# Start-up path reworked: conditioning row broadcast by the tensor engine into two PSUM banks, first sum of squares moved to the vector engine, and vector work reordered in the feed-forward loops

A Trainium2 kernel in raw Bass, reviewed for correctness before it was run.

## The reference

~~~python
import jax, jax.numpy as jnp
from jax import lax
import numpy as np
D_MODEL = 1024
BATCH = 1
SEQ = 512
DEPTH = 2
CHUNK = 64
Q_BLOCK = 128
N_MIXERS = 3
D_FF = 2816
EPS = 1e-6
A_HEADS = 8
A_KV_HEADS = 2
A_GROUP = A_HEADS // A_KV_HEADS
A_HEAD_DIM = 128
IDX_HEADS = 8
IDX_DIM = 64
TOPK_MAX = 256
A_SIZES = (A_HEADS * A_HEAD_DIM, A_KV_HEADS * A_HEAD_DIM, A_KV_HEADS * A_HEAD_DIM, IDX_HEADS * IDX_DIM, IDX_DIM, IDX_HEADS)
B_HEADS = 8
B_HEAD_DIM = 128
B_SIZES = (B_HEADS * B_HEAD_DIM, B_HEADS * B_HEAD_DIM, B_HEADS * B_HEAD_DIM, B_HEADS, B_HEADS * B_HEAD_DIM)
C_HEADS = 4
C_KEY_DIM = D_MODEL // 2
C_VAL_DIM = D_MODEL
C_HK = C_KEY_DIM // C_HEADS
C_HV = C_VAL_DIM // C_HEADS
C_GATE_RANK = 16
C_GATE_TAU = 16.0
C_SIZES = (C_KEY_DIM, C_KEY_DIM, C_VAL_DIM, C_VAL_DIM, C_GATE_RANK)
N_A = len(range(0, DEPTH, N_MIXERS))
N_B = len(range(1, DEPTH, N_MIXERS))
N_C = len(range(2, DEPTH, N_MIXERS))
kernel_name = "hybrid_dsa_fox_gla_macaron_adaln"
def split_cols(a, sizes):
    return jnp.split(a, list(np.cumsum(sizes[:-1])), axis=-1)
def rms_norm(x, gain=None):
    xf = x.astype(jnp.float32)
    y = xf * lax.rsqrt(jnp.mean(xf * xf, axis=-1, keepdims=True) + EPS)
    if gain is not None:
        y = y * gain.astype(jnp.float32)
    return y.astype(x.dtype)
def modulate(h, shift, scale):
    return h * (1 + scale[:, None, :]) + shift[:, None, :]
def swiglu(h, w_gu, w_down):
    g, u = jnp.split(h @ w_gu, 2, axis=-1)
    return (jax.nn.silu(g) * u) @ w_down
def to_blocks(a, nb):
    return jnp.moveaxis(a.reshape(a.shape[0], nb, Q_BLOCK, *a.shape[2:]), 1, 0)
def from_blocks(o):
    o = jnp.moveaxis(o, 0, 1)
    return o.reshape(o.shape[0], o.shape[1] * o.shape[2], *o.shape[3:])
def dsa_mixer(h, w_in, q_gain, k_gain, w_out):
    B, S, _ = h.shape
    q, k, v, iq, ik, iw = split_cols(h @ w_in, A_SIZES)
    q = rms_norm(q.reshape(B, S, A_KV_HEADS, A_GROUP, A_HEAD_DIM), q_gain)
    k = rms_norm(k.reshape(B, S, A_KV_HEADS, A_HEAD_DIM), k_gain)
    v = v.reshape(B, S, A_KV_HEADS, A_HEAD_DIM)
    iq = iq.reshape(B, S, IDX_HEADS, IDX_DIM)
    iw = iw * (IDX_HEADS ** -0.5 * IDX_DIM ** -0.5)
    topk = min(TOPK_MAX, S // 4)
    nb = S // Q_BLOCK
    key_pos = jnp.arange(S)
    scale = A_HEAD_DIM ** -0.5
    def block(args):
        qb, iqb, iwb, blk = args
        q_pos = blk * Q_BLOCK + jnp.arange(Q_BLOCK)
        limit = (q_pos // CHUNK + 1) * CHUNK
        admissible = key_pos[None, :] < limit[:, None]
        dots = jax.nn.relu(jnp.einsum('bqhd,bsd->bqhs', iqb, ik))
        score = jnp.einsum('bqh,bqhs->bqs', iwb, dots).astype(jnp.float32)
        score = jnp.where(admissible[None], score, -jnp.inf)
        _, idx = lax.top_k(score, topk)
        valid = idx < limit[None, :, None]
        k_sel = jax.vmap(lambda kb, ib: kb[ib])(k, idx)
        v_sel = jax.vmap(lambda vb, ib: vb[ib])(v, idx)
        logits = jnp.einsum('bqgrd,bqkgd->bqgrk', qb, k_sel).astype(jnp.float32) * scale
        logits = jnp.where(valid[:, :, None, None, :], logits, -jnp.inf)
        p = jax.nn.softmax(logits, axis=-1).astype(v.dtype)
        return jnp.einsum('bqgrk,bqkgd->bqgrd', p, v_sel)
    o = lax.map(block, (to_blocks(q, nb), to_blocks(iq, nb), to_blocks(iw, nb), jnp.arange(nb)))
    return from_blocks(o).reshape(B, S, A_HEADS * A_HEAD_DIM) @ w_out
def fox_mixer(h, w_in, f_bias, q_gain, k_gain, w_out):
    B, S, _ = h.shape
    q, k, v, fz, g = split_cols(h @ w_in, B_SIZES)
    q = rms_norm(q.reshape(B, S, B_HEADS, B_HEAD_DIM), q_gain)
    k = rms_norm(k.reshape(B, S, B_HEADS, B_HEAD_DIM), k_gain)
    v = v.reshape(B, S, B_HEADS, B_HEAD_DIM)
    log_f = jax.nn.log_sigmoid((fz + f_bias).astype(jnp.float32))
    cum = jnp.cumsum(log_f, axis=1)
    cum_keys = jnp.transpose(cum, (0, 2, 1))[:, :, None, :]
    nb = S // Q_BLOCK
    key_pos = jnp.arange(S)
    scale = B_HEAD_DIM ** -0.5
    def block(args):
        qb, cumb, blk = args
        q_pos = blk * Q_BLOCK + jnp.arange(Q_BLOCK)
        causal = key_pos[None, :] <= q_pos[:, None]
        logits = (jnp.einsum('bqhd,bshd->bhqs', qb, k).astype(jnp.float32) * scale
                  + jnp.transpose(cumb, (0, 2, 1))[..., None] - cum_keys)
        logits = jnp.where(causal[None, None], logits, -jnp.inf)
        p = jax.nn.softmax(logits, axis=-1).astype(v.dtype)
        return jnp.einsum('bhqs,bshd->bqhd', p, v)
    o = lax.map(block, (to_blocks(q, nb), to_blocks(cum, nb), jnp.arange(nb)))
    o = from_blocks(o).reshape(B, S, B_HEADS * B_HEAD_DIM)
    return (o * jax.nn.sigmoid(g)) @ w_out
def gla_mixer(h, w_in, w_gate_up, b_gate, o_gain, w_out):
    B, S, _ = h.shape
    q, k, v, r, a_low = split_cols(h @ w_in, C_SIZES)
    log_a = jax.nn.log_sigmoid((a_low @ w_gate_up + b_gate).astype(jnp.float32)) / C_GATE_TAU
    n = S // CHUNK
    def chunks(a, d):
        return jnp.transpose(a.astype(jnp.float32).reshape(B, n, CHUNK, C_HEADS, d), (1, 0, 3, 2, 4))
    qc_all = chunks(q, C_HK) * (C_HK ** -0.5)
    kc_all = chunks(k, C_HK)
    vc_all = chunks(v, C_HV)
    la_all = chunks(log_a, C_HK)
    tri = jnp.tril(jnp.ones((CHUNK, CHUNK), dtype=bool))
    def step(state, inp):
        qc, kc, vc, lac = inp
        b = jnp.cumsum(lac, axis=2)
        diff = b[:, :, :, None, :] - b[:, :, None, :, :]
        decay = jnp.exp(jnp.where(tri[None, None, :, :, None], diff, -jnp.inf))
        attn = jnp.einsum('bhid,bhjd,bhijd->bhij', qc, kc, decay)
        o = (jnp.einsum('bhij,bhjv->bhiv', attn, vc)
             + jnp.einsum('bhid,bhdv->bhiv', qc * jnp.exp(b), state))
        b_last = b[:, :, -1:, :]
        state = (jnp.exp(b_last[:, :, 0, :])[..., None] * state
                 + jnp.einsum('bhjd,bhjv->bhdv', kc * jnp.exp(b_last - b), vc))
        return state, o
    state0 = jnp.zeros((B, C_HEADS, C_HK, C_HV), jnp.float32)
    _, o = lax.scan(step, state0, (qc_all, kc_all, vc_all, la_all))
    o = jnp.transpose(o, (1, 0, 3, 2, 4)).reshape(B, S, C_HEADS, C_HV).astype(h.dtype)
    o = rms_norm(o, o_gain).reshape(B, S, C_VAL_DIM)
    return (o * jax.nn.silu(r)) @ w_out
def setup_inputs(seed: int = 0) -> dict:
    key = jax.random.key(seed)
    ks = jax.random.split(key, 24)
    nrm = lambda k, shape, s: jax.random.normal(k, shape, jnp.float32) * s
    D = D_MODEL
    return {
        "x": nrm(ks[0], (BATCH, SEQ, D), 1.0),
        "c": nrm(ks[1], (BATCH, D), 1.0),
        "mod_w": nrm(ks[2], (DEPTH, D, 9 * D), 0.5 * D ** -0.5),
        "mod_b": nrm(ks[3], (DEPTH, 9 * D), 0.02),
        "ffn1_w_gu": nrm(ks[4], (DEPTH, D, 2 * D_FF), D ** -0.5),
        "ffn1_w_down": nrm(ks[5], (DEPTH, D_FF, D), D_FF ** -0.5),
        "ffn2_w_gu": nrm(ks[6], (DEPTH, D, 2 * D_FF), D ** -0.5),
        "ffn2_w_down": nrm(ks[7], (DEPTH, D_FF, D), D_FF ** -0.5),
        "post_gain": 1.0 + nrm(ks[8], (DEPTH, D), 0.02),
        "dsa_w_in": nrm(ks[9], (N_A, D, sum(A_SIZES)), D ** -0.5),
        "dsa_q_gain": 1.0 + nrm(ks[10], (N_A, A_HEAD_DIM), 0.02),
        "dsa_k_gain": 1.0 + nrm(ks[11], (N_A, A_HEAD_DIM), 0.02),
        "dsa_w_out": nrm(ks[12], (N_A, A_HEADS * A_HEAD_DIM, D), (A_HEADS * A_HEAD_DIM) ** -0.5),
        "fox_w_in": nrm(ks[13], (N_B, D, sum(B_SIZES)), D ** -0.5),
        "fox_f_bias": jax.random.uniform(ks[14], (N_B, B_HEADS), jnp.float32, 1.0, 4.0),
        "fox_q_gain": 1.0 + nrm(ks[15], (N_B, B_HEAD_DIM), 0.02),
        "fox_k_gain": 1.0 + nrm(ks[16], (N_B, B_HEAD_DIM), 0.02),
        "fox_w_out": nrm(ks[17], (N_B, B_HEADS * B_HEAD_DIM, D), (B_HEADS * B_HEAD_DIM) ** -0.5),
        "gla_w_in": nrm(ks[18], (N_C, D, sum(C_SIZES)), D ** -0.5),
        "gla_w_gate_up": nrm(ks[19], (N_C, C_GATE_RANK, C_KEY_DIM), C_GATE_RANK ** -0.5),
        "gla_b_gate": nrm(ks[20], (N_C, C_KEY_DIM), 0.1),
        "gla_o_gain": 1.0 + nrm(ks[21], (N_C, C_HV), 0.02),
        "gla_w_out": nrm(ks[22], (N_C, C_VAL_DIM, D), C_VAL_DIM ** -0.5),
    }
def reference(x, c, mod_w, mod_b, ffn1_w_gu, ffn1_w_down, ffn2_w_gu, ffn2_w_down, post_gain,
              dsa_w_in, dsa_q_gain, dsa_k_gain, dsa_w_out,
              fox_w_in, fox_f_bias, fox_q_gain, fox_k_gain, fox_w_out,
              gla_w_in, gla_w_gate_up, gla_b_gate, gla_o_gain, gla_w_out):
    cond = jax.nn.silu(c)
    for i in range(DEPTH):
        mod = cond @ mod_w[i] + mod_b[i]
        sh1, sc1, g1, sh2, sc2, g2, sh3, sc3, g3 = jnp.split(mod, 9, axis=-1)
        h = modulate(rms_norm(x), sh1, sc1)
        x = x + 0.5 * g1[:, None, :] * swiglu(h, ffn1_w_gu[i], ffn1_w_down[i])
        h = modulate(rms_norm(x), sh2, sc2)
        kind, j = i % N_MIXERS, i // N_MIXERS
        if kind == 0:
            y = dsa_mixer(h, dsa_w_in[j], dsa_q_gain[j], dsa_k_gain[j], dsa_w_out[j])
        elif kind == 1:
            y = fox_mixer(h, fox_w_in[j], fox_f_bias[j], fox_q_gain[j], fox_k_gain[j], fox_w_out[j])
        else:
            y = gla_mixer(h, gla_w_in[j], gla_w_gate_up[j], gla_b_gate[j], gla_o_gain[j], gla_w_out[j])
        x = x + g2[:, None, :] * y
        h = modulate(rms_norm(x), sh3, sc3)
        x = x + 0.5 * g3[:, None, :] * swiglu(h, ffn2_w_gu[i], ffn2_w_down[i])
        x = rms_norm(x, post_gain[i])
    return x
_drawn_inputs = setup_inputs
def setup_inputs(seed=0):
    import zlib
    import numpy as np
    out = dict(_drawn_inputs(seed))
    spreads = {}
    factors = {'dsa_q_gain': 8.0, 'dsa_k_gain': 8.0, 'fox_q_gain': 21.596, 'fox_k_gain': 8.0}
    for name, (base, spread) in spreads.items():
        noise = np.random.default_rng([zlib.crc32(name.encode()), seed]).standard_normal(out[name].shape)
        drawn = base * np.exp(spread * noise) if base else spread * noise
        out[name] = __import__('jax').numpy.asarray(drawn.astype(out[name].dtype))
    for name, factor in factors.items():
        out[name] = (out[name] * factor).astype(out[name].dtype)
    return out
~~~

## The kernel before

This version passed the check below.

Parts that the change does not touch are left out, as marked.

~~~python
from contextlib import ExitStack
import concourse.bass as bass
from concourse import mybir
from concourse.alu_op_type import AluOpType as ALU
F32 = mybir.dt.float32
F32R = mybir.dt.float32r
BF16 = mybir.dt.bfloat16
ACT = mybir.ActivationFunctionType
P = 128
D = 1024
SEQ = 512
KT = D // P
NB = SEQ // P
D_FF = 2816
FF_TILES = D_FF // P
THIRDS = [(0, 8), (8, 8), (16, FF_TILES - 16)]
EPS = 1e-6
HEADS = 8
KV_HEADS = 2
GROUP = HEADS // KV_HEADS
HD = 128
IDX_HEADS = 8
IDX_DIM = 64
CHUNK = 64
EARLY = 6
TOPK = 128
MASKED = -1e30
OUTSIDE = -2e38
TAKEN = -3e38
RING = 4
MOD_COLS = 9 * D // P
MOD_FIRST = 2 * KT
MOD_SLOTS = 8
MOD_RING = 4
NCOL = 2 * MOD_COLS + 2 * KT + 5
GAIN_AT = 2 * MOD_COLS
HEAD_AT = GAIN_AT + 2 * KT
BOFF = [0, 128, 384, 768]
KEYS = 1280
TOFF = [0, 512, 896, 1152]
FFN_UNITS = 2 * FF_TILES + 3 * KT
DSA_UNITS = 5 + 2 * KV_HEADS + HEADS + KT
FOX_UNITS = 1 + 4 * HEADS + KT
FFN_BASE = [0, FFN_UNITS + DSA_UNITS, 2 * FFN_UNITS + DSA_UNITS, 3 * FFN_UNITS + DSA_UNITS + FOX_UNITS]
DSA_BASE = FFN_UNITS
FOX_BASE = 3 * FFN_UNITS + DSA_UNITS
UNITS = 4 * FFN_UNITS + DSA_UNITS + FOX_UNITS
def first_tile(t):
    return KT * (1 - t % 2) + t // 2
FFN_TILES = [MOD_FIRST, MOD_FIRST + 48, MOD_FIRST + 96, 2 * MOD_COLS]
def third_units(f, t):
    base = FFN_BASE[f] + sum(2 * THIRDS[u][1] + KT for u in range(t))
    return base, base + 2 * THIRDS[t][1]
def up_tiles(f, t, pair):
    if f == 3 or t == 2:
        return range(0)
# ... lines 57 to 64 left out
def build(nc, xt, cvec, columns, mod_t, w_units, out):
    ctx = ExitStack()
    with ctx:
        def sb(name, shape, dt=F32):
            return ctx.enter_context(nc.sbuf_tensor(name, shape, dt))
        def sem(name):
            return ctx.enter_context(nc.semaphore(name))
# ... lines 72 to 111 left out
        ARENA = 6400
# ... lines 113 to 127 left out
        ikd = piece(4864, SEQ)
        dsa_k = piece(5376, 2 * SEQ).rearrange("p (t n) -> p t n", t=2)
        dsa_vT = piece(1280, 2 * SEQ).rearrange("p (t n) -> p t n", t=2)
        dsa_S = [piece(KEYS * (1 + n), KEYS) for n in range(4)]
        gain_sum, gain_sq = piece(0, SEQ), piece(SEQ, 2 * SEQ).rearrange("p (t n) -> p t n", t=2)
        fox_qk = piece(0, 2 * SEQ).rearrange("p (t n) -> p t n", t=2)
        fox_vT = piece(1024, SEQ)
        fox_sig = piece(1536, 2 * SEQ).rearrange("p (t n) -> p t n", t=2)
        fox_nb = piece(2560, 2 * SEQ).rearrange("p (t n) -> p t n", t=2)
        fox_S = [piece(3584, KEYS), piece(4864, KEYS)]
        cum = piece(4864, SEQ)
        cum_hi, cum_lo = hid_hi[0:HEADS, KT - 1, :], hid_lo[0:HEADS, KT - 1, :]
        bank = [ctx.enter_context(nc.psum_tensor(f"bank{i}", [P, SEQ], F32)) for i in range(8)]
        first_sq = [sq[:, 0, :], sq[:, 1, :], ssum[:, :]]
        S_BANK, T_BANK, KV_BANK, STAT, RB, MODB, OB, VB = (4, 5), (6, 2), (2, 3), 3, 6, 5, 7, 4
        K_BANK = (2, 6)
        raw_in = [sem(f"raw_in{s}") for s in range(RING)]
        hi_ready, lo_ready, unit_done, evicted = sem("hi_ready"), sem("lo_ready"), sem("unit_done"), sem("evicted")
        x_in = [sem(f"x_in{k}") for k in range(KT)]
        c_in, cols_in, const_ready, bf_ready, cond_ready, one_added = (
            sem("c_in"), sem("cols_in"), sem("const_ready"), sem("bf_ready"), sem("cond_ready"), sem("one_added"))
        first_in = [sem(f"first_in{s}") for s in range(MOD_SLOTS)]
        ring_in = [sem(f"ring_in{s}") for s in range(MOD_RING)]
        mod_done, sq_summed, h_full = sem("mod_done"), sem("sq_summed"), sem("h_full")
        sq_ready, ssum_added, stat_done = sem("sq_ready"), sem("ssum_added"), sem("stat_done")
        var_ready, rstd_ready, root_ready, rb_ready = sem("var_ready"), sem("rstd_ready"), sem("root_ready"), sem("rb_ready")
        normed, h_rounded, h_ready = sem("normed"), sem("h_rounded"), sem("h_ready")
        act_out, hid_rounded, hid_ready = sem("act_out"), sem("hid_rounded"), sem("hid_ready")
        posted = sem("posted")
        linked = sem("linked")
        iq_rounded, ik_rounded, ik_split = sem("iq_rounded"), sem("ik_rounded"), sem("ik_split")
        ik_spread, iw_turned, dots_done, relu_ready, relu_used = (
            sem("ik_spread"), sem("iw_turned"), sem("dots_done"), sem("relu_ready"), sem("relu_used"))
        qk_sq, qk_stat, k_rb, k_ready = sem("qk_sq"), sem("qk_stat"), sem("k_rb"), sem("k_ready")
        v_turned, v_rounded, v_ready = sem("v_turned"), sem("v_rounded"), sem("v_ready")
        q_rounded, q_split, qk_normed, qk_rounded = sem("q_rounded"), sem("q_split"), sem("qk_normed"), sem("qk_rounded")
# ... lines 164 to 173 left out
        def _(sp):
            def load(s, k=KT):
                if s >= RING:
                    sp.wait_ge(lo_ready, s - RING + 1)
                sp.dma_start(wraw[:, s % RING, 0:k, :], w_units[s, :, 0:k * P].rearrange("p (k n) -> p k n", k=k)).then_inc(raw_in[s % RING], 16)
            def first_mod(t):
                if t >= MOD_SLOTS:
                    sp.wait_ge(mod_done, t - MOD_SLOTS + 1)
                sp.dma_start(tile_slot(t), mod_t[first_tile(t), :, :]).then_inc(first_in[t % MOD_SLOTS], 16)
            for k in range(KT):
                sp.dma_start(xT[:, k, :], xt[k, :, :]).then_inc(x_in[k], 16)
            first_mod(0)
            first_mod(1)
            for s in range(RING):
                load(s)
            for t in range(2, MOD_FIRST):
                first_mod(t)
            for f in range(4):
                for t, (f0, k) in enumerate(THIRDS):
                    up, down = third_units(f, t)
                    for s in range(max(up, RING), down):
                        load(s)
                    for s in range(down, down + KT):
                        load(s, k)
                if f == 0:
                    for s in range(DSA_BASE, DSA_BASE + DSA_UNITS):
                        load(s)
                if f == 2:
                    for s in range(FOX_BASE, FOX_BASE + FOX_UNITS):
                        load(s)
            for d in range(KT):
                sp.wait_ge(posted, KT + d + 1)
                sp.dma_start(out[d, :, :], xT[:, d, :]).then_inc(stored, 16)
            sp.wait_ge(stored, 16 * KT)
        @block.gpsimd
        def _(pool):
            pool.memset(ident[:, :], 0.0).then_inc(const_ready, 1)
            pool.memset(causal[:, :], 0.0).then_inc(const_ready, 1)
            pool.memset(ones[:, :], 1.0).then_inc(const_ready, 1)
            pool.memset(minus_half[:, :], -0.5).then_inc(const_ready, 1)
            pool.wait_ge(const_ready, 4)
            pool.affine_select(out=ident[:, :], in_=ident[:, :], compare_op=ALU.not_equal, fill=1.0, base=0,
                               pattern=[[-1, P]], channel_multiplier=1).then_inc(const_ready, 1)
            pool.affine_select(out=causal[:, :], in_=causal[:, :], compare_op=ALU.is_ge, fill=MASKED, base=0,
                               pattern=[[-1, P]], channel_multiplier=1).then_inc(const_ready, 1)
            def fetch(t):
                pool.wait_ge(mod_done, max(t - MOD_RING + 1, MOD_FIRST))
                pool.dma_start(tile_slot(t), mod_t[t, :, :]).then_inc(ring_in[t % MOD_RING], 16)
            def job(j, n, at=0):
# ... lines 223 to 244 left out
            job(2, 8)
            def lo(n):
                pool.wait_ge(hi_ready, n + 1)
                pool.tensor_tensor(wlo[:, n % RING, :, :], wraw[:, n % RING, :, :],
                                   whi[:, n % RING, :, :].bitcast(F32), ALU.subtract).then_inc(lo_ready, 1)
            pool.wait_ge(lo_ready, DSA_BASE + 12)
            for j in range(HEADS):
# ... lines 252 to 272 left out
        NORM_JOB = [0, 1, 5, 6, 7, 8, 17, 18]
        SUMS_BEFORE = [0, 1, 2, 3, 3, 4, 5, 6]
        POST_RB = 4
        ROOTS_BEFORE = [0, 1, 3, 4, 5, 6, 15, 16]
        LAST_UNIT = {st: down + KT + 3 for st, down in (
            (1, third_units(0, 2)[1]), (2, DSA_BASE + 17), (3, third_units(1, 2)[1]), (5, third_units(2, 2)[1]),
            (6, FOX_BASE + 33), (7, third_units(3, 2)[1]))}
        @block.scalar
        def _(act):
            def hi(s, i=0):
                if s >= UNITS:
                    return
                act.wait_ge(raw_in[s % RING], 16 * (s // RING + 1) + 16 * i)
                if s >= RING:
                    act.wait_ge(unit_done, s - RING + 1 + RING * i)
                act.activation(whi[:, s % RING, :, :], wraw[:, s % RING, :, :], ACT.Copy).then_inc(hi_ready, 1)
            def first_square(k):
                act.wait_ge(x_in[k], 16)
                if k >= 3:
                    act.wait_ge(sq_summed, k - 2)
                act.activation(first_sq[k % 3], xT[:, k, :], ACT.Square).then_inc(sq_ready, 1)
            def square(st, d):
                if d == 0:
                    act.wait_ge(stat_done, SUMS_BEFORE[st])
                    act.activation(ssum[:, :], xT[:, 0, :], ACT.Square).then_inc(sq_ready, 1)
                else:
                    if d >= 3:
                        act.wait_ge(ssum_added, 6 * (SUMS_BEFORE[st] - 1) + d - 2)
                    act.activation(sq[:, d % 2, :], xT[:, d, :], ACT.Square).then_inc(sq_ready, 1)
            def round_h(v, layer, which):
                sh = MOD_COLS * layer + 3 * KT * which
                for k in range(KT):
                    act.wait_ge(normed, KT * v + k + 1)
                    act.activation(h_hi[:, k, :], dve_tmp[:, k % 2, :], ACT.Identity, bias=modc[:, sh + k:sh + k + 1],
                                   scale=1.0).then_inc(h_rounded, 1)
            def first_h(k):
                act.wait_ge(normed, k + 1)
                if k >= 2:
                    act.wait_ge(h_ready, k - 1)
                act.activation(sq[:, k % 2, :], dve_tmp[:, k % 2, :], ACT.Identity, bias=modc[:, k:k + 1], scale=1.0)\
                    .then_inc(h_full, 1)
                act.wait_ge(h_full, k + 1)
                act.activation(h_hi[:, k, :], sq[:, k % 2, :], ACT.Copy).then_inc(h_rounded, 1)
            def ffn(f, st):
                for t, (f0, k) in enumerate(THIRDS):
                    up, down = third_units(f, t)
                    def up_body(up, i, h0):
                        for q in range(2):
                            s = up + 2 * q
                            act.wait_ge(unit_done, s + 2 + 4 * i)
                            if s >= 4:
                                act.wait_ge(evicted, s - 2 + 4 * i)
                            act.activation(act_tmp[:, q, :], bank[s % 4][:, :], ACT.Silu).then_inc(act_out, 1)
                            hi(s + 4, i)
                            hi(s + 5, i)
# ... lines 328 to 343 left out
            def gain_square(d):
                if d >= 3:
                    act.wait_ge(gsum_added, d - 2)
                dst = gain_sum if d == 0 else gain_sq[:, d % 2, :]
                act.activation(dst, xT[:, d, :], ACT.Square, scale=gains[:, d:d + 1]).then_inc(gsq_ready, 1)
            def down_stats(down, st):
                for d in range(KT):
                    act.wait_ge(evicted, down + d + 1)
                    square(st, d)
                    if st == 3:
                        gain_square(d)
                    hi(down + d + 4)
            def exps(J, S, b):
                act.wait_ge(negmax_ready, J + 1)
                slot = J % len(S)
                sb_ = S[slot][:, BOFF[b]:BOFF[b] + (b + 1) * P]
                act.activation(sb_, sb_, ACT.Exp, bias=negmax[:, slot, b:b + 1], scale=1.0,
                               accum_out=rowsum[:, slot, b:b + 1]).then_inc(exp_done, 1)
            def round_pt(J, t):
                act.wait_ge(p_turned, NB * J + t + 1)
                if J and t == 0:
                    act.wait_ge(pv_done, J)
                act.activation(pt_hi[:, TOFF[t]:TOFF[t] + (NB - t) * P],
                               bank[T_BANK[t % 2]][:, 0:(NB - t) * P], ACT.Copy).then_inc(pt_rounded, 1)
            act.dma_start(cond[:, :], cvec[0:1, :].broadcast_to([P, D])).then_inc(c_in, 16)
            act.dma_start(cols[:, :], columns[:, :]).then_inc(cols_in, 16)
            act.wait_ge(c_in, 16)
            act.activation(cond[:, :], cond[:, :], ACT.Silu).then_inc(cond_ready, 1)
            for k in range(KT):
                first_square(k)
            hi(0)
            hi(1)
            first_h(0)
            hi(2)
            hi(3)
            for k in range(1, KT):
                first_h(k)
            ffn(0, 1)
            round_h(1, 0, 1)
            U = DSA_BASE
            for n in range(4):
                act.wait_ge(unit_done, U + max(n + 1, 2))
                act.activation(hid_hi[:, n, :], bank[(U + n) % 2][:, :], ACT.Copy).then_inc(iq_rounded, 1)
                hi(U + n + 4)
            for g in range(KV_HEADS):
                act.wait_ge(unit_done, U + 6 + g)
                act.activation(sq[:, g, :], bank[(U + 5 + g) % 2][:, :], ACT.Square).then_inc(qk_sq, 1)
                hi(U + 8 + g)
            act.wait_ge(ik_spread, 32)
            for r, src in ((0, ikx), (64, ikd)):
                act.activation(ik_hi[r:r + 64, :], src[r:r + 64, :], ACT.Copy).then_inc(ik_rounded, 1)
            hi(U + 10)
            def dsa_v_unit(g, n):
                act.wait_ge(unit_done, n + 1)
                act.wait_ge(evicted, n)
                act.activation(dsa_vT[:, g, :], bank[n % 2][:, :], ACT.Copy).then_inc(evicted, 1)
                hi(n + 4)
            dsa_v_unit(0, U + 7)
# ... lines 402 to 408 left out
            for j in range(HEADS):
                if j == 2:
                    for g in range(KV_HEADS):
                        act.wait_ge(qk_normed, g + 1)
                        act.activation(qk[:, g, :], dsa_k[:, g, :], ACT.Copy).then_inc(qk_rounded, 1)
                n = U + 8 + j
                act.wait_ge(unit_done, n + 1)
                act.wait_ge(qk_stat, max(j, 1))
                act.activation(sq[:, j % 2, :], bank[n % 2][:, :], ACT.Square).then_inc(qk_sq, 1)
                if j >= 2:
                    act.wait_ge(q_split, j - 1)
                act.activation(act_tmp[:, j % 2, :], bank[n % 2][:, :], ACT.Copy, scale=head_gain(0))\
                    .then_inc(evicted, 1)
                act.wait_ge(evicted, n + 1)
                act.activation(hid_hi[:, j, :], act_tmp[:, j % 2, :], ACT.Copy).then_inc(q_rounded, 1)
                hi(n + 4)
            dsa_v_unit(1, U + 16)
            for g in range(KV_HEADS):
                act.wait_ge(v_turned, g + 1)
                act.activation(v_hi[:, g, :, :], bank[T_BANK[g]][:, :], ACT.Copy).then_inc(v_rounded, 1)
            for j in range(HEADS + 3):
                for b in range(NB):
# ... lines 431 to 434 left out
                if j >= 3:
                    act.wait_ge(pv_done, j - 2)
                    act.activation(hid_hi[:, j - 3, :], bank[OB][:, :], ACT.Copy).then_inc(hid_rounded, 1)
            down_stats(U + 17, 2)
            round_h(2, 0, 2)
# ... lines 440 to 443 left out
            U = FOX_BASE
# ... lines 445 to 449 left out
            act.wait_ge(ls_ready, 1)
            act.activation(z_small, z_small, ACT.Ln, bias=ones[0:HEADS, 0:1], scale=1.0).then_inc(ls_ready, 1)
            def fox_units(j):
                n = U + 1 + 4 * j
                for q in range(2):
                    act.wait_ge(unit_done, n + q + 1)
                    if q == 0 and j:
                        act.wait_ge(qk_stat, 9 + j)
                    act.activation(act_tmp[:, q, :], bank[(n + q) % 2][:, :], ACT.Square).then_inc(qk_sq, 1)
                    hi(n + q + 4)
                act.wait_ge(nb_done, j + 1)
                act.activation(fox_nb[:, j % 2, :], bank[OB][:, :], ACT.Copy).then_inc(nb_ready, 1)
                act.wait_ge(unit_done, n + 3)
                act.wait_ge(evicted, n + 2)
                act.activation(fox_vT, bank[n % 2][:, :], ACT.Copy).then_inc(evicted, 1)
                for q in range(2):
                    act.wait_ge(qk_normed, 3 + 2 * j + q)
                    act.activation(qk[:, q, :], fox_qk[:, q, :], ACT.Copy).then_inc(qk_rounded, 1)
                act.wait_ge(v_turned, 3 + j)
                act.activation(v_hi[:, j % 2, :, :], bank[VB][:, :], ACT.Copy).then_inc(v_rounded, 1)
                hi(n + 6)
                act.wait_ge(unit_done, n + 4)
# ... lines 472 to 475 left out
            for j in range(HEADS + 1):
                J = HEADS + j
# ... lines 478 to 485 left out
                if j:
                    act.wait_ge(gated, j)
                    act.activation(hid_hi[:, j - 1, :], dve_tmp[:, 1, :], ACT.Copy).then_inc(hid_rounded, 1)
                if j + 1 < HEADS:
                    fox_units(j + 1)
# ... lines 491 to 494 left out
        def _(dve):
            links = [0]
            def link(ins):
                links[0] += 1
                ins.then_inc(linked, 1)
                dve.wait_ge(linked, links[0])
            def lo(s, i=0):
                if s >= UNITS:
                    return
                dve.wait_ge(hi_ready, s + 1 + RING * i)
                dve.tensor_tensor(wlo[:, s % RING, :, :], wraw[:, s % RING, :, :], whi[:, s % RING, :, :].bitcast(F32),
                                  ALU.subtract).then_inc(lo_ready, 1)
            def mod_column(t):
                if t < MOD_FIRST:
                    col = first_tile(t)
                    dve.wait_ge(first_in[t % MOD_SLOTS], 16 * (t // MOD_SLOTS + 1))
                else:
                    col = t
                    dve.wait_ge(ring_in[t % MOD_RING], 16 * ((t - MOD_FIRST) // MOD_RING + 1))
                src = tile_slot(t)
                dve.tensor_tensor_reduce(out=src, in0=src, in1=cond[:, :], scale=1.0, scalar=cols[:, col:col + 1],
                                         op0=ALU.mult, op1=ALU.add, accum_out=modc[:, col:col + 1])\
                    .then_inc(mod_done, 1)
            def add_sq(st, d):
                if 1 <= d <= 6:
                    dve.wait_ge(sq_ready, KT * SUMS_BEFORE[st] + d + 1)
                    if d >= 2:
                        dve.wait_ge(ssum_added, 6 * (SUMS_BEFORE[st] - 1) + d - 1)
                    dve.tensor_tensor(ssum[:, :], ssum[:, :], sq[:, d % 2, :], ALU.add).then_inc(ssum_added, 1)
            def split_roots(j, n):
                dve.wait_ge(rstd_ready, j + 1)
                link(dve.tensor_copy(root[:, j % 2, 0, 0:n], rstd[:, j % 2, 0:n]))
                dve.tensor_tensor(root[:, j % 2, 1, 0:n], rstd[:, j % 2, 0:n], root[:, j % 2, 0, 0:n].bitcast(F32),
                                  ALU.subtract).then_inc(root_ready, 1)
            def spread_rstd(st):
                j = NORM_JOB[st]
                dve.wait_ge(stat_done, SUMS_BEFORE[st] + 1)
                dve.tensor_scalar(var[:, j % 2, 0:NB], bank[OB][:, 0:NB], 1.0 / D, EPS, ALU.mult, ALU.add)\
                    .then_inc(var_ready, 1)
# ... lines 534 to 537 left out
            def spread_both():
                j, n = NORM_JOB[3] % 2, NORM_JOB[4] % 2
                dve.wait_ge(stat_done, 4)
                link(dve.tensor_scalar(gain_sums[:, :], bank[OB][:, NB:2 * NB], 1.0 / D, None, ALU.mult))
                dve.tensor_scalar(var[:, j, 0:NB], bank[OB][:, 0:NB], 1.0 / D, EPS, ALU.mult, ALU.add)\
# ... lines 543 to 546 left out
                link(dve.tensor_tensor(gain_sums[:, :], gain_sums[:, :], rstd[:, j, 0:NB], ALU.mult))
                dve.tensor_scalar(var[:, n, 0:NB], gain_sums[:, :], EPS, None, ALU.add).then_inc(var_ready, 1)
                split_roots(NORM_JOB[3], NB)
                dve.wait_ge(rstd_ready, NORM_JOB[4] + 1)
# ... lines 551 to 553 left out
            def norm(v, st, layer, which, fused=False):
                base = MOD_COLS * layer + 3 * KT * which
                dve.wait_ge(mod_done, base + 2 * KT)
                column = modc[:, base + KT:base + 2 * KT]
                if fused:
# ... lines 559 to 577 left out
            def make_gate(layer, which):
                base = MOD_COLS * layer + 3 * KT * which + 2 * KT
                dve.wait_ge(mod_done, base + KT)
                link(dve.tensor_scalar(gate[:, :], modc[:, base:base + KT], 0.5, None, ALU.mult))
            def add_x(s, d, i, g):
                dve.wait_ge(unit_done, s + 1 + 4 * i)
                dve.scalar_tensor_tensor(out=xT[:, bass.ds(i * 4 + d, 1), :], in0=bank[s % 4][:, :].unsqueeze(1),
                                         scalar=g[:, bass.ds(i * 4 + d, 1)], in1=xT[:, bass.ds(i * 4 + d, 1), :],
                                         op0=ALU.mult, op1=ALU.add).then_inc(evicted, 1)
            def down_stats(down, st, g):
                for d in range(KT):
                    add_x(down + d, d, 0, g)
# ... lines 590 to 593 left out
                            dve.wait_ge(gsum_added, d - 2)
                        dve.tensor_tensor(gain_sum, gain_sum, gain_sq[:, (d - 1) % 2, :], ALU.add)\
                            .then_inc(gsum_added, 1)
                    if d:
                        lo(down + d + 3)
            def ffn(f, st):
                for t, (f0, k) in enumerate(THIRDS):
                    up, down = third_units(f, t)
                    tile0 = HID_BASE[("ffn", f)] + f0
                    pair0 = PAIR_BASE[f] + f0
                    for n in range(k):
                        s, q = up + 2 * n, n % 2
                        for m in up_tiles(f, t, n):
                            mod_column(m)
                        dve.wait_ge(act_out, pair0 + n + 1)
                        dve.tensor_tensor(dve_tmp[:, q, :], act_tmp[:, q, :], bank[(s + 1) % 4][:, :], ALU.mult)\
                            .then_inc(evicted, 2)
                        lo(s + 4)
                        dve.wait_ge(hid_rounded, tile0 + n + 1)
                        dve.tensor_tensor(hid_lo[:, n, :], dve_tmp[:, q, :], hid_hi[:, n, :].bitcast(F32),
                                          ALU.subtract).then_inc(hid_ready, 1)
                        lo(s + 5)
                    if t == 0:
                        make_gate(f // 2, 2 * (f % 2))
                    if t < 2:
                        for d in range(KT):
                            for m in down_tiles(f, t, d):
                                mod_column(m)
                            add_x(down + d, d, 0, gate)
                            lo(down + d + 4)
                    else:
                        down_stats(down, st, gate)
            def post(st, layer):
                spread_rstd(st)
                for d in range(KT):
                    at = KT * layer + d
                    dve.scalar_tensor_tensor(out=xT[:, d, :], in0=xT[:, d, :], scalar=gains[:, at:at + 1],
                                             in1=bank[RB][:, :], op0=ALU.mult, op1=ALU.mult).then_inc(posted, 1)
            def mask_rows(J, S, b, bias, scale):
                dve.wait_ge(s_done, NB * J + b + 1)
                if J >= len(S) and b == 0:
                    dve.wait_ge(p_turned, NB * (J - len(S) + 1))
# ... lines 636 to 652 left out
            def split_pt(J, t):
                dve.wait_ge(pt_rounded, NB * J + t + 1)
                at, w = TOFF[t], (NB - t) * P
                dve.tensor_tensor(pt_lo[:, at:at + w], bank[T_BANK[t % 2]][:, 0:w], pt_hi[:, at:at + w].bitcast(F32),
                                  ALU.subtract).then_inc(pt_ready, 1)
            def split_v(slot, src, n):
                dve.wait_ge(v_rounded, n)
                dve.tensor_tensor(v_lo[:, slot, :, :], src[:, :].rearrange("p (b n) -> p b n", b=NB),
                                  v_hi[:, slot, :, :].bitcast(F32), ALU.subtract).then_inc(v_ready, 1)
            dve.wait_ge(const_ready, 6)
            dve.tensor_copy(ident_r[:, :], ident[:, :])
            dve.tensor_copy(ident_b[:, :], ident[:, :]).then_inc(bf_ready, 1)
            dve.wait_ge(cols_in, 16)
            groups = cols[:, 0:2 * MOD_COLS].rearrange("p (g n) -> p g n", g=6)[:, :, KT:2 * KT]
            dve.tensor_scalar(groups, groups, 1.0, None, ALU.add).then_inc(one_added, 1)
            dve.tensor_scalar(kgain[:, 0:1], head_gain(1), float(HD) ** 0.5, None, ALU.mult)
            dve.tensor_scalar(kgain[:, 1:2], head_gain(3), float(HD) ** 0.5, None, ALU.mult).then_inc(one_added, 1)
            dve.wait_ge(one_added, 2)
            dve.wait_ge(cond_ready, 1)
            mod_column(0)
            mod_column(1)
            spread_rstd(0)
            def first_norm(k):
                dve.wait_ge(mod_done, 2 * k + 2)
                if k >= 2:
                    dve.wait_ge(h_full, k - 1)
                dve.scalar_tensor_tensor(out=dve_tmp[:, k % 2, :], in0=xT[:, k, :], scalar=modc[:, KT + k:KT + k + 1],
                                         in1=bank[RB][:, :], op0=ALU.mult, op1=ALU.mult).then_inc(normed, 1)
            first_norm(0)
            lo(0)
            lo(1)
            for k in range(1, KT):
                mod_column(2 * k)
                mod_column(2 * k + 1)
                first_norm(k)
            ffn(0, 1)
            norm(1, 1, 0, 1)
            U = DSA_BASE
            for n in range(4):
                dve.wait_ge(iq_rounded, n + 1)
                dve.tensor_tensor(hid_lo[:, n, :], bank[(U + n) % 2][:, :], hid_hi[:, n, :].bitcast(F32), ALU.subtract)\
                    .then_inc(evicted, 1)
                lo(U + 4 + n)
            dve.wait_ge(unit_done, U + 5)
            dve.tensor_copy(ikx[0:72, :], bank[(U + 4) % 2][0:72, :]).then_inc(evicted, 1)
            for g in range(KV_HEADS):
                dve.wait_ge(qk_sq, g + 1)
                dve.tensor_scalar(dsa_k[:, g, :], bank[(U + 5 + g) % 2][:, :], kgain[:, 0:1], None, ALU.mult)\
# ... lines 701 to 752 left out
            dve.tensor_scalar(var[:, 1, 0:NB * EARLY], bank[STAT][:, 0:NB * EARLY], 1.0, HD * EPS, ALU.mult,
                              ALU.add).then_inc(var_ready, 1)
            top_k(3, 10, 16)
            dve.wait_ge(qk_stat, 1 + HEADS)
            dve.tensor_scalar(var[:, 0, NB * EARLY:], bank[STAT][:, NB * EARLY:NB * HEADS], 1.0, HD * EPS, ALU.mult,
                              ALU.add).then_inc(var_ready, 1)
            dve.wait_ge(rstd_ready, 4)
            for j in range(HEADS + 3):
# ... lines 761 to 783 left out
                if j >= 3:
                    dve.wait_ge(hid_rounded, HID_BASE["dsa"] + j - 2)
                    dve.tensor_tensor(hid_lo[:, j - 3, :], bank[OB][:, :], hid_hi[:, j - 3, :].bitcast(F32),
                                      ALU.subtract).then_inc(hid_ready, 1)
            dve.wait_ge(mod_done, 6 * KT)
            down_stats(U + 17, 2, modc[:, 5 * KT:6 * KT])
            norm(2, 2, 0, 2)
# ... lines 791 to 798 left out
            U = FOX_BASE
            z, z_small = dve_tmp[0:HEADS, 0, :], dve_tmp[0:HEADS, 1, :]
            dve.wait_ge(unit_done, U + 1)
            dve.memset(sq[0:HEADS, 0, :], 1.0)
            dve.tensor_scalar(z, bank[U % 2][0:HEADS, :], f_bias[:, 0:1], None, ALU.add).then_inc(evicted, 1)
            dve.wait_ge(evicted, U + 1)
            dve.scalar_tensor_tensor(out=z_small, in0=z, scalar=-1.0, in1=z, op0=ALU.mult, op1=ALU.min)\
# ... lines 806 to 837 left out
            for j in range(HEADS + 1):
                J = HEADS + j
# ... lines 840 to 864 left out
                if j + 1 < HEADS:
                    fox_units(j + 1)
            dve.wait_ge(mod_done, MOD_COLS + 6 * KT)
            down_stats(U + 33, 6, modc[:, MOD_COLS + 5 * KT:MOD_COLS + 6 * KT])
            norm(5, 6, 1, 2)
# ... lines 870 to 872 left out
        def _(pe):
# ... lines 874 to 882 left out
            def unit(s, i, dst, K, A_hi, A_lo, free, ready=None):
                pe.wait_ge(lo_ready, s + 1 + RING * i)
                if free > 0 or not isinstance(i, int):
                    pe.wait_ge(evicted, free + RING * i)
                for k in range(K):
                    if ready is not None:
# ... lines 889 to 894 left out
            def pair(s, i, banks, free, v=None):
                pe.wait_ge(lo_ready, s + 2 + RING * i)
                if s > 2 or not isinstance(i, int):
                    pe.wait_ge(evicted, free + RING * i)
                for k in range(KT):
                    if v is not None:
# ... lines 901 to 915 left out
            def stat(st):
# ... lines 917 to 930 left out
                keep_warm(2, st)
                pe.wait_ge(sq_ready, KT * (SUMS_BEFORE[st] + 1))
                for b in range(NB):
                    ins = pe.matmul(bank[OB][:, b:b + 1], sq[:, 1, b * P:(b + 1) * P], ones[:, 0:1], start=False,
                                    stop=True, skip_group_check=True)
                ins.then_inc(stat_done, 1)
                keep_warm(8, st)
                pe.wait_ge(root_ready, ROOTS_BEFORE[st] + 1)
                spread(bank[POST_RB if st == 3 else RB], NORM_JOB[st], 0).then_inc(rb_ready, 1)
                if st == 3:
                    keep_warm(8)
# ... lines 942 to 982 left out
                for t in range(NB):
                    cols_ = slice(TOFF[t], TOFF[t] + (NB - t) * P)
                    for n, (V, PT) in enumerate(((v_hi, pt_hi), (v_hi, pt_lo), (v_lo, pt_hi))):
                        ins = pe.matmul(bank[OB][:, t * P:SEQ], V[:, v, t, :], PT[:, cols_], start=(t == n == 0),
                                        stop=(t == NB - 1 and n == 2))
                ins.then_inc(pv_done, 1)
            def score(dst, q_hi, q_lo, k_hi, k_lo, last):
                pe.matmul(dst, q_hi, k_hi, start=True, stop=False)
                pe.matmul(dst, q_hi, k_lo, start=False, stop=False)
                return pe.matmul(dst, q_lo, k_hi, start=False, stop=last)
            def first_stat():
                pe.wait_ge(const_ready, 6)
                for k in range(KT):
                    pe.wait_ge(sq_ready, k + 1)
                    for b in range(NB):
                        ins = pe.matmul(bank[OB][:, b:b + 1], first_sq[k % 3][:, b * P:(b + 1) * P], ones[:, 0:1],
                                        start=(k == 0 and b == 0), stop=(k == KT - 1), skip_group_check=True)
                    ins.then_inc(sq_summed if k < KT - 1 else stat_done, 1)
                pe.wait_ge(root_ready, 1)
                spread(bank[RB], 0, 0).then_inc(rb_ready, 1)
            def first_units():
                def part(q0, k):
                    pe.wait_ge(lo_ready, q0 + 2)
                    pe.wait_ge(h_rounded, k + 1)
                    for q in (q0, q0 + 1):
                        with_hi(bank[q][:, :], q, k, h_hi[:, k, :], k == 0)
                    pe.wait_ge(h_ready, k + 1)
                    for q in (q0, q0 + 1):
                        ins = with_lo(bank[q][:, :], q, k, h_lo[:, k, :], k == KT - 1)
                    return ins
# ... lines 1013 to 1022 left out
            U = DSA_BASE
# ... lines 1024 to 1075 left out
            def dsa_score(j, b):
# ... lines 1077 to 1081 left out
                score(bank[S_BANK[b % 2]][:, 0:w], hid_hi[:, j, b * P:w], hid_lo[:, j, b * P:w], qk[:, g, 0:w],
                      qk[:, 2 + g, 0:w], True).then_inc(s_done, 1)
            def heads(j, lag, score_of, turn_of, pv_of):
                order = [(0, 0), (0, 1), (1, 0), (0, 2), (1, 1), (0, 3), (1, 2), (1, 3), (2, 0)]
# ... lines 1086 to 1108 left out
            U = FOX_BASE
            pair(U, 0, (U % 2, (U + 1) % 2), U, 4)
            def fox_units(j):
# ... lines 1112 to 1120 left out
                pe.matmul(bank[OB][:, :], head, cum_hi, start=True, stop=False)
                pe.matmul(bank[OB][:, :], head, cum_lo, start=False, stop=True).then_inc(nb_done, 1)
                pe.wait_ge(qk_sq, 12 + 2 * j)
                for q in range(2):
# ... lines 1125 to 1150 left out
            for j in range(HEADS + 1):
                J = HEADS + j
# ... lines 1153 to 1170 left out
HID_BASE = {("ffn", 0): 0, "dsa": 22, ("ffn", 1): 30, ("ffn", 2): 52, "fox": 74, ("ffn", 3): 82}
PAIR_BASE = [0, 22, 44, 66]
# ... lines 1173 to 1206 left out
def kernel(**inputs):
# ... lines 1208 to 1216 left out
    for name in ("xt", "cvec", "columns", "mod_t", "w_units"):
        a = _np.ascontiguousarray(laid[name])
        arrays[f"in_{name}_dram"] = a
        args.append(nc.dram_tensor(f"in_{name}_dram", a.shape, _mybir.dt.from_np(a.dtype), kind="ExternalInput").ap())
    args.append(nc.dram_tensor("out_0_dram", (KT, P, SEQ), _mybir.dt.float32, kind="ExternalOutput").ap())
# ... lines 1222 to 1225 left out
~~~

## The change

The conditioning vector is fetched and put through SiLU as one row instead of 128 copies. Two matmuls against a row of ones then spread it over all partitions into banks 4 and 5, and the first sixteen modulation columns read it there. ScalarE later copies it to SBUF for the remaining columns. The first RMS statistic is summed by VectorE into `ssum`, so TensorE needs one short pass. In the feed-forward loops, weight splits and evictions now come before modulation columns, so TensorE waits less for them.

~~~diff
--- before.py
+++ after.py
@@ -136,20 +136,25 @@
         fox_nb = piece(2560, 2 * SEQ).rearrange("p (t n) -> p t n", t=2)
         fox_S = [piece(3584, KEYS), piece(4864, KEYS)]
         cum = piece(4864, SEQ)
         cum_hi, cum_lo = hid_hi[0:HEADS, KT - 1, :], hid_lo[0:HEADS, KT - 1, :]
-        bank = [ctx.enter_context(nc.psum_tensor(f"bank{i}", [P, SEQ], F32)) for i in range(8)]
-        first_sq = [sq[:, 0, :], sq[:, 1, :], ssum[:, :]]
+        low = [ctx.enter_context(nc.psum_tensor(f"bank{i}", [P, SEQ], F32)) for i in range(4)]
+        middle = ctx.enter_context(nc.psum_tensor("bank45", [P, 2, SEQ], F32))
+        high = [ctx.enter_context(nc.psum_tensor(f"bank{i}", [P, SEQ], F32)) for i in (6, 7)]
+        bank = [b[:, :] for b in low] + [middle[:, n, :] for n in range(2)] + [b[:, :] for b in high]
+        cond_wide = middle.rearrange("p a n -> p (a n)")
         S_BANK, T_BANK, KV_BANK, STAT, RB, MODB, OB, VB = (4, 5), (6, 2), (2, 3), 3, 6, 5, 7, 4
         K_BANK = (2, 6)
         raw_in = [sem(f"raw_in{s}") for s in range(RING)]
         hi_ready, lo_ready, unit_done, evicted = sem("hi_ready"), sem("lo_ready"), sem("unit_done"), sem("evicted")
         x_in = [sem(f"x_in{k}") for k in range(KT)]
-        c_in, cols_in, const_ready, bf_ready, cond_ready, one_added = (
-            sem("c_in"), sem("cols_in"), sem("const_ready"), sem("bf_ready"), sem("cond_ready"), sem("one_added"))
+        c_in, cols_in, const_ready, bf_ready, one_added = (
+            sem("c_in"), sem("cols_in"), sem("const_ready"), sem("bf_ready"), sem("one_added"))
+        silu_ready, cond_spread, cond_kept, first_added = (
+            sem("silu_ready"), sem("cond_spread"), sem("cond_kept"), sem("first_added"))
         first_in = [sem(f"first_in{s}") for s in range(MOD_SLOTS)]
         ring_in = [sem(f"ring_in{s}") for s in range(MOD_RING)]
-        mod_done, sq_summed, h_full = sem("mod_done"), sem("sq_summed"), sem("h_full")
+        mod_done, h_full = sem("mod_done"), sem("h_full")
         sq_ready, ssum_added, stat_done = sem("sq_ready"), sem("ssum_added"), sem("stat_done")
         var_ready, rstd_ready, root_ready, rb_ready = sem("var_ready"), sem("rstd_ready"), sem("root_ready"), sem("rb_ready")
         normed, h_rounded, h_ready = sem("normed"), sem("h_rounded"), sem("h_ready")
         act_out, hid_rounded, hid_ready = sem("act_out"), sem("hid_rounded"), sem("hid_ready")
@@ -183,11 +188,15 @@
             for k in range(KT):
                 sp.dma_start(xT[:, k, :], xt[k, :, :]).then_inc(x_in[k], 16)
             first_mod(0)
             first_mod(1)
-            for s in range(RING):
-                load(s)
-            for t in range(2, MOD_FIRST):
+            load(0)
+            load(1)
+            first_mod(2)
+            first_mod(3)
+            load(2)
+            load(3)
+            for t in range(4, MOD_FIRST):
                 first_mod(t)
             for f in range(4):
                 for t, (f0, k) in enumerate(THIRDS):
                     up, down = third_units(f, t)
@@ -288,10 +297,10 @@
                 act.activation(whi[:, s % RING, :, :], wraw[:, s % RING, :, :], ACT.Copy).then_inc(hi_ready, 1)
             def first_square(k):
                 act.wait_ge(x_in[k], 16)
                 if k >= 3:
-                    act.wait_ge(sq_summed, k - 2)
-                act.activation(first_sq[k % 3], xT[:, k, :], ACT.Square).then_inc(sq_ready, 1)
+                    act.wait_ge(first_added, k - 2)
+                act.activation(ssum[:, :] if k == 0 else sq[:, k % 2, :], xT[:, k, :], ACT.Square).then_inc(sq_ready, 1)
             def square(st, d):
                 if d == 0:
                     act.wait_ge(stat_done, SUMS_BEFORE[st])
                     act.activation(ssum[:, :], xT[:, 0, :], ACT.Square).then_inc(sq_ready, 1)
@@ -364,12 +373,12 @@
                 if J and t == 0:
                     act.wait_ge(pv_done, J)
                 act.activation(pt_hi[:, TOFF[t]:TOFF[t] + (NB - t) * P],
                                bank[T_BANK[t % 2]][:, 0:(NB - t) * P], ACT.Copy).then_inc(pt_rounded, 1)
-            act.dma_start(cond[:, :], cvec[0:1, :].broadcast_to([P, D])).then_inc(c_in, 16)
+            act.dma_start(cond[0:1, :], cvec[0:1, :]).then_inc(c_in, 16)
             act.dma_start(cols[:, :], columns[:, :]).then_inc(cols_in, 16)
             act.wait_ge(c_in, 16)
-            act.activation(cond[:, :], cond[:, :], ACT.Silu).then_inc(cond_ready, 1)
+            act.activation(cond[0:1, :], cond[0:1, :], ACT.Silu).then_inc(silu_ready, 1)
             for k in range(KT):
                 first_square(k)
             hi(0)
             hi(1)
@@ -377,8 +386,10 @@
             hi(2)
             hi(3)
             for k in range(1, KT):
                 first_h(k)
+            act.wait_ge(mod_done, MOD_FIRST)
+            act.activation(cond[:, :], cond_wide, ACT.Copy).then_inc(cond_kept, 1)
             ffn(0, 1)
             round_h(1, 0, 1)
             U = DSA_BASE
             for n in range(4):
@@ -511,9 +522,10 @@
                 else:
                     col = t
                     dve.wait_ge(ring_in[t % MOD_RING], 16 * ((t - MOD_FIRST) // MOD_RING + 1))
                 src = tile_slot(t)
-                dve.tensor_tensor_reduce(out=src, in0=src, in1=cond[:, :], scale=1.0, scalar=cols[:, col:col + 1],
+                dve.tensor_tensor_reduce(out=src, in0=src, in1=cond_wide if t < MOD_FIRST else cond[:, :],
+                                         scale=1.0, scalar=cols[:, col:col + 1],
                                          op0=ALU.mult, op1=ALU.add, accum_out=modc[:, col:col + 1])\
                     .then_inc(mod_done, 1)
             def add_sq(st, d):
                 if 1 <= d <= 6:
@@ -602,26 +614,26 @@
                     tile0 = HID_BASE[("ffn", f)] + f0
                     pair0 = PAIR_BASE[f] + f0
                     for n in range(k):
                         s, q = up + 2 * n, n % 2
-                        for m in up_tiles(f, t, n):
-                            mod_column(m)
                         dve.wait_ge(act_out, pair0 + n + 1)
                         dve.tensor_tensor(dve_tmp[:, q, :], act_tmp[:, q, :], bank[(s + 1) % 4][:, :], ALU.mult)\
                             .then_inc(evicted, 2)
                         lo(s + 4)
+                        lo(s + 5)
                         dve.wait_ge(hid_rounded, tile0 + n + 1)
                         dve.tensor_tensor(hid_lo[:, n, :], dve_tmp[:, q, :], hid_hi[:, n, :].bitcast(F32),
                                           ALU.subtract).then_inc(hid_ready, 1)
-                        lo(s + 5)
+                        for m in up_tiles(f, t, n):
+                            mod_column(m)
                     if t == 0:
                         make_gate(f // 2, 2 * (f % 2))
                     if t < 2:
                         for d in range(KT):
+                            add_x(down + d, d, 0, gate)
+                            lo(down + d + 4)
                             for m in down_tiles(f, t, d):
                                 mod_column(m)
-                            add_x(down + d, d, 0, gate)
-                            lo(down + d + 4)
                     else:
                         down_stats(down, st, gate)
             def post(st, layer):
                 spread_rstd(st)
@@ -667,9 +679,14 @@
             dve.tensor_scalar(groups, groups, 1.0, None, ALU.add).then_inc(one_added, 1)
             dve.tensor_scalar(kgain[:, 0:1], head_gain(1), float(HD) ** 0.5, None, ALU.mult)
             dve.tensor_scalar(kgain[:, 1:2], head_gain(3), float(HD) ** 0.5, None, ALU.mult).then_inc(one_added, 1)
             dve.wait_ge(one_added, 2)
-            dve.wait_ge(cond_ready, 1)
+            for k in range(1, KT):
+                dve.wait_ge(sq_ready, k + 1)
+                if k >= 2:
+                    dve.wait_ge(first_added, k - 1)
+                dve.tensor_tensor(ssum[:, :], ssum[:, :], sq[:, k % 2, :], ALU.add).then_inc(first_added, 1)
+            dve.wait_ge(cond_spread, 1)
             mod_column(0)
             mod_column(1)
             spread_rstd(0)
             def first_norm(k):
@@ -684,8 +701,9 @@
             for k in range(1, KT):
                 mod_column(2 * k)
                 mod_column(2 * k + 1)
                 first_norm(k)
+            dve.wait_ge(cond_kept, 1)
             ffn(0, 1)
             norm(1, 1, 0, 1)
             U = DSA_BASE
             for n in range(4):
@@ -991,14 +1009,17 @@
                 pe.matmul(dst, q_hi, k_lo, start=False, stop=False)
                 return pe.matmul(dst, q_lo, k_hi, start=False, stop=last)
             def first_stat():
                 pe.wait_ge(const_ready, 6)
-                for k in range(KT):
-                    pe.wait_ge(sq_ready, k + 1)
-                    for b in range(NB):
-                        ins = pe.matmul(bank[OB][:, b:b + 1], first_sq[k % 3][:, b * P:(b + 1) * P], ones[:, 0:1],
-                                        start=(k == 0 and b == 0), stop=(k == KT - 1), skip_group_check=True)
-                    ins.then_inc(sq_summed if k < KT - 1 else stat_done, 1)
+                pe.wait_ge(silu_ready, 1)
+                for n in range(2):
+                    ins = pe.matmul(bank[4 + n], ones[0:1, :], cond[0:1, n * SEQ:(n + 1) * SEQ], start=True, stop=True)
+                ins.then_inc(cond_spread, 1)
+                pe.wait_ge(first_added, KT - 1)
+                for b in range(NB):
+                    ins = pe.matmul(bank[OB][:, b:b + 1], ssum[:, b * P:(b + 1) * P], ones[:, 0:1], start=(b == 0),
+                                    stop=True, skip_group_check=True)
+                ins.then_inc(stat_done, 1)
                 pe.wait_ge(root_ready, 1)
                 spread(bank[RB], 0, 0).then_inc(rb_ready, 1)
             def first_units():
                 def part(q0, k):
~~~

## The check

The check is the build for the chip, then a run in the instruction-level simulator with its race detector on. The run must end, and the outputs must be finite and agree with the reference within bounds. The ways it can end:

A. it passes
B. a data race: two accesses to the same memory (SBUF, PSUM or DRAM) that nothing orders, a PSUM bank conflict among them
C. a semaphore race: a wait that different increments can meet, or an increment or clear that is not ordered with a wait and can change what the wait sees
D. deadlock or hang: instructions wait on each other for ever, whether the build finds the cycle, the simulator stops, or the run times out
E. NaN or inf turns up in an output or on the way
F. wrong values: finite, but they differ from the reference by more than the check allows
G. a read of memory that was never written or still holds another tile's data, or an access out of bounds
H. the build refuses the kernel: no space, an operand or instruction that the hardware rules do not allow, or a check of the builder such as low-precision accumulation
I. the chip stops the program with an error

## The review, before the run

**Banks 4 and 5 (least trust).** PE writes them in `first_stat` after `silu_ready` and raises `cond_spread`. DVE waits `cond_spread` before `mod_column(0)`. ScalarE reads them after `act.wait_ge(mod_done, MOD_FIRST)`.
- `mod_done` reaches 16 exactly once tiles 0, 1 and the pairs 2k, 2k+1 for k=1..7 are done, so no DVE read overlaps the ScalarE copy. DVE then stops at `cond_kept`.
- PE's visible start-up work goes to bank 7 (`OB`), bank 6 (`RB`) and banks 0–3 (`first_units`, `bank[s % 4]`). None of it touches 4 or 5.
- The unseen part is `keep_warm`, which may dump into `MODB` = 5. Its visible calls are in `stat`, which depends on DVE work after `cond_kept`. `first_stat` has no such call.

**`cond`.** Row 0 is written by DMA (`c_in`), then by SiLU, then read by PE. The full-width overwrite waits on `mod_done`, which follows `cond_spread`, so the PE read is over. Rows 1–127 are first read after `cond_kept`, so no unwritten bytes are read.

**First sum.** Square 0 goes to `ssum`; squares 1..7 go to `sq[:, k % 2]`.
- Square 3 reuses the buffer of square 1 and waits `first_added` ≥ 1. Square 7 waits ≥ 5, which is the add of square 5. The two-buffer rule holds.
- DVE waits `sq_ready` ≥ k+1 and, from k=2, `first_added` ≥ k−1, so the `ssum` read-after-write is ordered on its own engine.
- There are seven increments and PE waits `KT - 1` = 7.
- `sq_ready` still totals 8 and `stat_done` still totals 1, so `SUMS_BEFORE` stays valid. `ssum_added` is untouched.
- The next `ssum` write waits `stat_done`. `first_h` reuses `sq` only after `normed`, which follows that statistic.

**Written bits.** In `bank[OB]`, column 0 starts the bank and columns 1–3 use `start=False` over cleared bits, so they overwrite. This is right for a single pass. Banks 4 and 5 each get one `start=True` matmul of 512 columns.

**Operand rules.** `tensor_tensor_reduce` has one PSUM input and one SBUF input. As the Trainium skill's PSUM page has it, one PSUM tensor input is the VectorE limit. Its advanced details page allows one instruction to read several banks. Each matmul stays within one bank. The allocation is 4 + 2 + 2 = 8 banks, in order. Bank entries are now access patterns, and the visible `[:, :]`, `.unsqueeze(1)` and `.rearrange` uses suit those.

The broadcast needs `ones` to be 128 columns wide. Its allocation is not shown, but several visible uses slice columns `0:1`, which suggests a wider tensor.

**Deadlock.** DVE's new wait on `cond_kept` needs ScalarE past `first_h(7)`, which needs `normed` = 8 (already issued) and `h_ready` ≥ 6. The wait inside Pool's `fetch` needs only `mod_done` ≥ 16 to begin. SP's reordered loads contain no wait before `first_mod(8)`.

**Feed-forward order.** `lo(s + 5)` now precedes the `hid_rounded` wait.
- It needs `hi_ready` ≥ s+6. ScalarE issues `hi(s + 4, i)` and `hi(s + 5, i)` right after `act_out`, and `hi(s+5)` needs `unit_done` ≥ s+2, already met.
- SP's `load(s+5)` needs `lo_ready` ≥ s+2, also already met.
- The `wlo` slot (s+1)%4 was last read by unit s+1, which is ordered through `hi_ready`.
- Modulation columns move within the same iteration. The count before `make_gate` (24 needed in the first block) is unchanged, and all finish before third 2.

**Semaphores.** `mod_done` and `first_added` are raised by DVE only, in order. The new semaphores each rise from one engine. The removed `cond_ready`, `sq_summed` and `first_sq` have no remaining visible use.

**Numerics.** The broadcast multiplies by 1.0. The sum of squares only changes its fp32 association, which is negligible beside the existing rounding.

Chances: A 86%, B 4%, C 1%, D 2%, E 1%, F 2%, G 1%, H 3%, I 0%.

Forecast: A.

## The result

The version passed the check. It also gave the right result on a Trainium2 chip.

## An earlier try

An earlier version of this change failed with a data race:

~~~text
PsumBankConflict: PSUM bank conflict (core 0): Activation READ(bank45) and the earlier DVE READ(bank45) both use PSUM bank 4, partitions 0-31, and nothing orders them: the earlier instruction is DVE instruction #30 and engine Activation is only synchronized with DVE instructions through #27. Two engines may not access one 2048-byte PSUM bank within the same 32-partition quadrant at the same time, reads included and whether or not their bytes overlap (here partitions 0-127 on DVE and 0-127 on Activation): the bank is one single-ported RAM per partition and the hardware does not arbitrate. On trn2 the NEFF runs to completion and NRT reports TRAINIUM_NC_ERROR_TYPE_PSUM_COLLISION (NRT_EXEC_COMPLETED_WITH_ERR, code 1004), a colliding read can return corrupted data and a colliding Activation or DVE write is mostly dropped; measured for every pairing of a PE write, an Activation read or write and a DVE read or write in one block, clean across quadrants and across banks. Order the two with a semaphore wait, or put them on different banks. (neuron-cc's scheduler fences such pairs, in a pass concourse does not run; Tile serializes the accesses to each PSUM bank.)
[cut]
~~~

From that version to this one:

~~~diff
--- before.py
+++ after.py
@@ -381,20 +381,20 @@
             for k in range(KT):
                 first_square(k)
             hi(0)
             hi(1)
             first_h(0)
             hi(2)
             hi(3)
             for k in range(1, KT):
                 first_h(k)
-                if k == 1:
-                    act.activation(cond[:, :], cond_wide, ACT.Copy).then_inc(cond_kept, 1)
+            act.wait_ge(mod_done, MOD_FIRST)
+            act.activation(cond[:, :], cond_wide, ACT.Copy).then_inc(cond_kept, 1)
             ffn(0, 1)
             round_h(1, 0, 1)
             U = DSA_BASE
             for n in range(4):
                 act.wait_ge(unit_done, U + max(n + 1, 2))
                 act.activation(hid_hi[:, n, :], bank[(U + n) % 2][:, :], ACT.Copy).then_inc(iq_rounded, 1)
                 hi(U + n + 4)
             for g in range(KV_HEADS):
                 act.wait_ge(unit_done, U + 6 + g)
~~~

## Why

**Banks 4 and 5 at start-up.** This is where the earlier try failed. It issued the ScalarE copy of `cond_wide` inside the loop at `if k == 1:`, after `first_h(1)` and before `first_h(2)`.

At that point ScalarE had only waited for `normed` ≥ 2. VectorE still had `mod_column(4)` to `mod_column(15)` in its program, each reading `cond_wide`. The message reports an Activation read and a DVE read on bank 4 with "nothing orders them". Both sides only read, and that is enough for a conflict.

The passing version moves the copy after the loop and puts `act.wait_ge(mod_done, MOD_FIRST)` before it. `MOD_FIRST` is 16. VectorE runs tiles 0 and 1, then two more for each k from 1 to 7, so `mod_done` reaches 16 when VectorE's last read of `cond_wide` has finished. The other direction is closed by `dve.wait_ge(cond_kept, 1)`. Later columns read `cond[:, :]` in SBUF.

The new position may be enough by itself. `first_h(7)` waits for `normed` = 8, and `first_norm(7)` waits `mod_done` ≥ 16 before it runs. Position without the wait was not run, so the evidence does not separate the two.

The wait alone, at the old place, would have deadlocked by the code (not run).
- ScalarE would stand on `mod_done` ≥ 16 before `first_h(2)`, with `h_full` at 2.
- VectorE would stand at `first_norm(4)`, which needs `h_full` ≥ 3 and comes before `mod_column(10)`, with `mod_done` at 10.

**PE writes against the readers.** Two matmuls, one per bank, each start their own group. The second carries `.then_inc(cond_spread, 1)`, and VectorE waits on it before `mod_column(0)`. The Trainium skill's TensorE page says matmuls complete in program order, so one increment on the last covers both banks.

**`cond` in SBUF.** Only row 0 is loaded now. Rows 1 to 127 are unwritten until the copy. With `dve.wait_ge(cond_kept, 1)`, no later column can read them unwritten or while they are being written. The copy also overwrites row 0, which PE read. That read precedes `cond_spread`, hence every `mod_done`.

**First sum of squares.** Square k ≥ 3 goes to `sq[:, k % 2, :]` after `first_added` ≥ k − 2, which is the add of square k − 2, the slot's previous content. VectorE waits for its own previous add before touching `ssum` again. Seven increments meet PE's wait for `KT - 1`. A wait for one add fewer, `first_added` ≥ k − 3, would have let a square overwrite one not yet added.

**Statistic in `bank[OB]`.** Only `b == 0` starts the bank; the other three columns find clear bits and overwrite. With one pass nothing accumulates. `stat_done` still rises once and `sq_ready` eight times, so the later thresholds built on `SUMS_BEFORE` keep their meaning.

**Feed-forward order.** `lo(s + 5)` now stands before the wait on `hid_rounded`. ScalarE issues `hi(s + 5, i)` straight after the Silu of the same pair; it needs `unit_done` ≥ s + 2, which that Silu already waited for. Modulation columns stay in the same iteration, so those of the first third's up loop are still issued before `make_gate`, which runs only at `t == 0`.

**Not settled.** The runs do not show how much time the change saves, or what each part contributes. Lines left out, such as `keep_warm`, are covered only by the pass.

## On a chip

A simulator pass leaves open whether accesses the program orders on paper also stay apart at the chip's own timing, and the Trainium skill's PSUM page says the hardware does not arbitrate bank collisions, reads included. For this version that gap is narrowed by the stated right result on a Trainium2 chip; nothing shown tells how many chip runs there were.

## The review in hindsight

The forecast of A was right. The deciding step was "`mod_done` reaches 16 exactly once tiles 0, 1 and the pairs 2k, 2k+1 for k=1..7 are done, so no DVE read overlaps the ScalarE copy." It counted the increments against the wait and treated two reads of one bank as a hazard. The earlier try failed in exactly that place, which the review also named as least trusted.

Two steps were thinner than they could be. The deadlock paragraph lists "`h_ready` ≥ 6" without asking who raises it. The printed code narrows this but does not close it. VectorE's `first_norm(7)` already needed `h_full` ≥ 6, so `first_h(5)` and `h_ready` ≥ 4, before it could leave the loop; those four cannot depend on VectorE work behind the new `cond_kept` wait, or the passing earlier kernel would have hung. For 5 and 6, the earlier kernel's VectorE could run only modulation columns before its wait on `act_out`, which ScalarE raises after `first_h(7)`. The lines that raise `h_ready` are not shown, so for those two the pass settles it.

The review also did not note that `first_norm(7)` waits for `mod_done` ≥ 16, which orders the copy a second time through `normed`.

## What to carry to other kernels

When a value moves from SBUF into PSUM and a second engine also reads it there, order reads against reads: the earlier try failed with two readers of one bank and no writer involved. Count the first engine's reads and check that the second engine's wait cannot be met before the last of them has finished. Before adding such a wait, check that the first engine can reach the count without anything the waiting engine does later in its own program.
